# A change to a kernel

A Trainium2 kernel in Tile for eight cores. Each change is traced through the code before it is run; then its result is given, and at the end why.

## The inputs

From the reference program:

~~~python
D_MODEL = 2048
BATCH = 1
SEQ = 256
DEPTH = 1
GDN_HEADS = 8
GDN_DK = 128
GDN_DV = 128
GDN_CONV = 4
GDN_CHUNK = 64
FOX_HEADS = 8
FOX_DH = 128
FOX_BLOCK = 128
MEM_LEN = 256
MEM_HEADS = 4
MEM_DH = 256
D_FF = 4 * D_MODEL
N_BRANCH = 3
EPS = 1e-6
GDN_QK = GDN_HEADS * GDN_DK
GDN_V = GDN_HEADS * GDN_DV
GDN_QKV = 2 * GDN_QK + GDN_V
FOX_W = FOX_HEADS * FOX_DH
MEM_W = MEM_HEADS * MEM_DH
IN_SPLITS = (GDN_QKV, GDN_V, GDN_HEADS, GDN_HEADS, FOX_W, FOX_W, FOX_W, FOX_HEADS, MEM_W, N_BRANCH * D_MODEL)
D_IN = 2 * GDN_QK + 2 * GDN_V + 2 * GDN_HEADS + 3 * FOX_W + FOX_HEADS + MEM_W + N_BRANCH * D_MODEL
kernel_name = "hybrid_gdn_fox_memory_block"
_drawn_inputs = setup_float32
def setup_float32(seed: int = 0) -> dict:
    key = jax.random.key(0)
    ks = jax.random.split(key, 24)
    L, D = DEPTH, D_MODEL
    nrm = lambda k, shape, fan_in: jax.random.normal(k, shape, jnp.float32) * (fan_in ** -0.5)
    gain = lambda k, shape: 1.0 + 0.02 * jax.random.normal(k, shape, jnp.float32)
    a_log = jnp.log(jax.random.uniform(ks[5], (L, GDN_HEADS), jnp.float32, 1.0, 16.0))
    dt = jnp.exp(jax.random.uniform(ks[6], (L, GDN_HEADS), jnp.float32, np.log(1e-3), np.log(1e-1)))
    dt_bias = dt + jnp.log(-jnp.expm1(-dt))
    return {
        "x": jax.random.normal(ks[0], (BATCH, SEQ, D), jnp.float32),
        "mem": jax.random.normal(ks[1], (BATCH, MEM_LEN, D), jnp.float32),
        "g_mix": gain(ks[2], (L, D)),
        "w_in": nrm(ks[3], (L, D, D_IN), D),
        "conv_w": nrm(ks[4], (L, GDN_CONV, GDN_QKV), GDN_CONV),
        "a_log": a_log,
        "dt_bias": dt_bias,
        "gdn_norm_g": gain(ks[7], (L, GDN_DV)),
        "fox_b_f": jax.random.uniform(ks[8], (L, FOX_HEADS), jnp.float32, 1.0, 4.0),
        "fox_q_norm": gain(ks[9], (L, FOX_DH)),
        "fox_k_norm": gain(ks[10], (L, FOX_DH)),
        "g_mem": gain(ks[11], (L, D)),
        "w_mem_kv": nrm(ks[12], (L, D, 2 * MEM_W), D),
        "mem_q_norm": gain(ks[13], (L, MEM_DH)),
        "mem_k_norm": gain(ks[14], (L, MEM_DH)),
        "w_up_gdn": nrm(ks[15], (L, GDN_V, D), GDN_V),
        "w_up_fox": nrm(ks[16], (L, FOX_W, D), FOX_W),
        "w_up_mem": nrm(ks[17], (L, MEM_W, D), MEM_W),
        "w_out": nrm(ks[18], (L, D, D), D),
        "g_mlp": gain(ks[19], (L, D)),
        "w_ff1": nrm(ks[20], (L, D, D_FF), D),
        "w_ff2": nrm(ks[21], (L, D_FF, D), D_FF),
    }
def setup_float32(seed=0):
    import zlib
    import numpy as np
    out = dict(_drawn_inputs(seed))
    spreads = {}
    factors = {'g_mix': 4.197,
     'gdn_norm_g': 8.0,
     'fox_q_norm': 8.0,
     'fox_k_norm': 8.0,
     'g_mem': 8.0,
     'mem_q_norm': 8.0,
     'mem_k_norm': 8.0,
     'g_mlp': 3.354}
    for name, (base, spread) in spreads.items():
        noise = np.random.default_rng([zlib.crc32(name.encode()), seed]).standard_normal(out[name].shape)
        drawn = base * np.exp(spread * noise) if base else spread * noise
        out[name] = __import__('jax').numpy.asarray(drawn.astype(out[name].dtype))
    for name, factor in factors.items():
        out[name] = (out[name] * factor).astype(out[name].dtype)
    return out
def setup_inputs():
    return {k: jnp.asarray(v).astype(jnp.bfloat16) for k, v in setup_float32(0).items()}
~~~

## The kernel

This version passes the check below. Parts that the changes do not touch are left out, as marked.

~~~python
import numpy as np
import ml_dtypes
import concourse.bass as bass
from concourse import mybir
from concourse.replica_groups import get_hbm_peer
AF = mybir.ActivationFunctionType
ALU = mybir.AluOpType
AX = mybir.AxisListType
BF = mybir.dt.bfloat16
F32 = mybir.dt.float32
ALL = ("core_a", "core_b", "hbm")
EPS = 1e-6
# ... lines 13 to 34 left out
        J, I = i[:, None], i[None, :]
        b[:, 3 + l] = (I // (2 * w) == J // (2 * w)) & ((I // w) % 2 == 1) & ((J // w) % 2 == 0)
    return f, b.astype(ml_dtypes.bfloat16)
def kernel(tc, ins, outs):
    nc = tc.nc
    V, S, G, T, D = nc.vector, nc.scalar, nc.gpsimd, nc.tensor, nc.sync
# ... lines 41 to 43 left out
    btab_d = nc.inline_tensor(btab_np, name="btab")
# ... lines 45 to 47 left out
    with tc.sbuf_pool(name="sb", bufs=1) as sb, tc.psum_pool(name="pb", bufs=3) as pb, \
            tc.psum_pool(name="pg", bufs=3) as pg, tc.psum_pool(name="po", bufs=2) as po:
        def st(shape, dt, name, **kw):
            return sb.tile(shape, dt, name=name, **kw)
        def big(name):
            return pb.tile([128, 512], F32, name=name, tag="big")
        def chain(name, shape=None, dt=F32):
            return pg.tile(shape or [128, 512], dt, name=name, tag="chain")
# ... lines 56 to 62 stand in the diff
            if len(loads) >= window:
                tc.add_manual_dep(i, loads[-window].name, dep_sync, reason="load window")
            loads.append(i)
        pid = D.partition_id()
        par = pid % 2
        mine, theirs = par * 1024, 1024 - par * 1024
        hp = (pid // 2) * 256
        pidT = T.partition_id()
        own = (pidT % 2) * 128
        oth = 128 - own
        def rows_of(src, r0, n, c0, w):
            return src[bass.ds(r0, n), bass.ds(c0, w)].rearrange("(a p) f -> p a f", p=128)
        win, wkv = ins["w_in"][0], ins["w_mem_kv"][0]
        btab = st([128, 10, 128], BF, "btab")
# ... lines 77 to 112 stand in the diff
        ld(ftab[:], ftab_d[:, :, :])
        ld(btab[:, 1:, :], btab_d[:, 1:, :])
        mt = st([128, 2, 1024], BF, "mt", tag="mt")
        ld(mt[:], ins["mem"][0][:, bass.ds(mine, 1024)].rearrange("(t p) f -> p t f", p=128))
        Wm = st([128, 8, 3, 256], BF, "Wm", tag="wm")
        ld(Wm[:, :, 1, :], rows_of(wkv, mine, 1024, hp, 256))
        ld(Wm[:, :, 0, :], rows_of(win, mine, 1024, hp + 7192, 256))
        ld(Wm[:, :, 2, :], rows_of(wkv, mine, 1024, hp + 1024, 256))
        Wz = st([128, 8, 4, 256], BF, "Wz", tag="wz")
        for j, c0 in enumerate((3072, 6160, 4112, 5136)):
# ... lines 123 to 130 stand in the diff
            for i, r0 in enumerate((mine, theirs)):
                ld(Wg[b][:, 8 * i:8 * i + 8, :], rows_of(win, r0, 1024, pid * 256 + (8216 + 2048 * b), 256))
        def load_ff1(j, tag):
            t = st([128, 8, 1024], BF, f"W1{j}", tag=tag)
            for i in range(4):
                r0 = 1024 * j + 256 * i
                ld(t[:, 2 * i:2 * i + 2, :], ins["w_ff1"][0, r0:r0 + 256, :].rearrange("(a p) f -> p a f", p=128))
# ... lines 138 to 147 stand in the diff
            return tc.collective(replica_groups=[list(range(8))], shared_outs=[t[:] for t in bufs], sems=n)
        def gather(cc, sems, dst, src, a2a=False):
            sem = sems.pop(0)
            pat = dict(rearrange="R p S f -> S p R f") if a2a else dict(repeat="R p f -> S p R f")
            inc = cc.remote_dma_broadcast_einops(dst, src, remote_sem=sem, **pat)
            cc.wait_inc(sem, inc, acquire=[dst])
        def swap(cc, sems, pairs):
            use = [sems.pop(0) for _ in pairs]
            for arm in tc.SwitchCoreId([mybir.EngineType.Pool], n=128):
                p = get_hbm_peer(arm.pa)
                for sem, (dst, src) in zip(use, pairs):
# ... lines 159 to 166 stand in the diff
            onesf = st([128, 128], F32, "onesf")
            V.memset(onesf[:], 1.0)
# ... lines 169 to 171 left out
            def powr(dst, src, scale, eps, e=-0.5):
                n = src.shape[-1]
                G.tensor_scalar(dst, src, scale, eps, op0=ALU.mult, op1=ALU.add)
# ... lines 175 to 180 stand in the diff
                T.transpose(ps[:], src[:], btab[:n, 0, :n])
                V.tensor_copy(dst, ps[:])
            def transposed(src, dst, g0, name):
                for i in range(2):
                    ps = chain(f"tp{name}{i}", [128, 4, 256], BF)
                    for kb in range(4):
                        for tt in range(2):
                            c = (4 * i + kb) * 128
# ... lines 189 to 202 stand in the diff
                             start=kb == 0, stop=kb == 7)
# ... lines 204 to 242 stand in the diff
            for tt in range(2):
                T.matmul(rbp[:, tt * 128:tt * 128 + 128], lhsT=rst[:, tt:tt + 1].to_broadcast([128, 128]),
# ... lines 245 to 278 stand in the diff
            V.tensor_reduce(s6[:].rearrange("p t c -> p (t c)"), s24[:].rearrange("p t c h -> p (t c) h"), axis=AX.X, op=ALU.add)
            sv = st([128, 2, 3], F32, "sv")
            V.tensor_tensor(sv[:], s6[:], rx.unsqueeze(2).to_broadcast([128, 2, 3]), op=ALU.mult)
            beta = st([128, 2], F32, "beta")
            sp = st([128, 2, 2], F32, "sp")
            V.tensor_scalar(sp[:, :, 0], sv[:, :, 1], hbf[:, 1:2], None, op0=ALU.add)
            V.tensor_scalar(sp[:, :, 1], sv[:, :, 2], hbf[:, 2:3], -1.0, op0=ALU.add, op1=ALU.mult)
# ... lines 286 to 288 left out
            S.activation(ea[:], hbf[:, 0:1], AF.Exp)
            S.activation(ab[:], ab[:], AF.Exp, scale=-1.0)
            S.activation(ab[:], ab[:], AF.Ln, bias=1.0)
            V.scalar_tensor_tensor(sp[:], sp[:], 0.0, ab[:], op0=ALU.max, op1=ALU.add)
            gd = st([128, 2], F32, "gd")
            V.tensor_scalar(gd[:], sp[:, :, 0], ea[:], -1.0, op0=ALU.mult, op1=ALU.mult)
            spf = sp[:, :, 1]
# ... lines 296 to 309 stand in the diff
                return ps
            for w, act in ((1, MT), (0, XT)):
                ps = chain(f"mqk{w}")
                for tt in range(2):
                    proj_n(act, lambda kb: Wm[:, kb, w, :], 256, tt, ps[:, tt * 256:tt * 256 + 256])
                d = mS[:, 512 * w:512 * w + 512]
                S.copy(d[:, 0:256], ps[:, 0:256])
                V.tensor_copy(d[:, 256:512], ps[:, 256:512])
# ... lines 318 to 349 stand in the diff
                             start=True, stop=True)
            nq = st([128, 4], F32, "nq")
            V.tensor_scalar(nq[:], nqk[:], 4 * EPS, None, op0=ALU.add)
            r2b = st([128, 2], F32, "r2b")
            V.reciprocal(r2b[:], nq[:, 0:2])
            V.tensor_tensor(r2b[:], r2b[:], beta[:], op=ALU.mult)
# ... lines 356 to 358 left out
            kq = chain("kq", [128, 3, 128])
# ... lines 360 to 366 left out
            swap(cc, sems, [(zvR[:], zvS[:]), (fR[:], fS[:])])
# ... lines 368 to 380 left out
            for l in range(1, 7):
                for tt in range(2):
# ... lines 383 to 390 left out
                    n = st([128, 2, 128], BF, f"TN{l}{tt}", tag=f"TN{tt}", bufs=2)
                    lo = 0 if l < 6 else 1
                    V.tensor_tensor(n[:, lo:, :], t[:, lo:, :], ps[:, lo:2, :], op=ALU.subtract)
                    TA[tt] = n
            BT = st([128, 128], BF, "BT")
# ... lines 396 to 402 stand in the diff
            vtp = small("vtp", [128, 2, 128], BF)
            for tt in range(2):
                T.transpose(vtp[:, tt, :], v2[:, tt * 128:tt * 128 + 128], ident)
# ... lines 406 to 408 left out
            fp = small("fp", [128, 3, 128])
            T.matmul(fp[:, 0, :], lhsT=spf[:, 0:1].to_broadcast([128, 128]), rhs=Up, start=True, stop=True)
# ... lines 411 to 419 left out
            for tt in range(2):
# ... lines 421 to 425 left out
                for j in range(2):
                    S.activation(junk[:, :128], f[:, 128 * j:128 * j + 128], AF.Square, scale=rx[:, tt:tt + 1],
                                 accum_out=fst[:, tt, j:j + 1])
                v = st([128, 128], BF, f"Vf{tt}")
                S.activation(v[:], ps[:, 128:256], AF.Copy, scale=rx[:, tt:tt + 1])
                Vf.append(v)
                t = st([128, 128], F32, f"zt{tt}")
                S.activation(t[:], ps[:, 0:128], AF.Tanh, scale=hr[:, tt, :])
# ... lines 434 to 440 stand in the diff
            V.tensor_tensor(fr[:], fr[:], rx.unsqueeze(2).to_broadcast([128, 2, 2]), op=ALU.mult)
            ftp = small("ftp", [128, 2, 256], BF)
            for tt in range(2):
                fn = st([128, 2, 128], BF, f"fn{tt}")
# ... lines 445 to 458 stand in the diff
                p = st([128, n], BF, "p" + name)
                V.tensor_scalar(p[:], e[:], sm[:], None, op0=ALU.mult)
                return p
            ptp = small("ptp", [128, 3, 128], BF)
            for tt in range(2):
                n = 128 * (tt + 1)
                lp = small(f"lp{tt}", [128, 256])
                T.matmul(lp[:, :n], lhsT=fqT[:, tt * 128:tt * 128 + 128], rhs=fkT[:, :n], start=True, stop=True)
                lg = st([128, n], F32, f"lg{tt}")
                V.tensor_tensor(lg[:], lp[:, :n], fb[:, tt:2 * tt + 1, :].rearrange("p a f -> p (a f)"), op=ALU.add)
# ... lines 469 to 472 left out
            V.tensor_copy(fPT[:], ptp[:])
            fo = small("fo", [128, 256])
# ... lines 475 to 499 stand in the diff
                Vm.append(v)
            mr = st([128, 4], F32, "mr")
            powr(mr[:], mst[:], 1.0 / 256, EPS)
            V.tensor_tensor(mr[:], mr[:], rst[:], op=ALU.mult)
            mT = []
# ... lines 505 to 511 stand in the diff
                t = st([128, 2, 256], BF, f"mT{w}")
                if w == 0:
                    for h in range(2):
                        V.tensor_scalar(t[:, h, :], tp[:, h, :], gmm[:, h:h + 1], None, op0=ALU.mult)
                else:
                    S.copy(t[:], tp[:])
                mT.append(t)
            mpp = small("mpp", [128, 2, 256], BF)
# ... lines 520 to 533 left out
            gather(cc, sems, OT[2][:], omT[:])
# ... lines 535 to 540 left out
            def delta_out(tt):
# ... lines 542 to 544 left out
                else:
                    T.matmul(oa[:], lhsT=PT[:, 2, :], rhs=Z[:, 0, :], start=True, stop=False)
                    T.matmul(oa[:], lhsT=PT[:, 1, :], rhs=Z[:, 1, :], start=False, stop=True)
                c = slice(tt, tt + 1)
                S.activation(junk[:, :128], oa[:], AF.Square, accum_out=ost[:, c])
                V.scalar_tensor_tensor(ost[:, c], ost[:, c], 1.0 / 128, eq[:, c], op0=ALU.mult, op1=ALU.add)
                G.tensor_tensor(orr[:, c], ost[:, c], cst[:, 0:1], op=ALU.pow)
                og = st([128, 128], BF, f"og{tt}")
                V.scalar_tensor_tensor(og[:], oa[:], orr[:, c], zs[tt][:], op0=ALU.mult, op1=ALU.mult)
# ... lines 554 to 560 stand in the diff
            R1 = st([128, 128], BF, "R1")
            V.tensor_tensor(R1[:], Vr[:, 1, :], bz[:], op=ALU.subtract)
            z1 = chain("z1", [128, 128])
            T.matmul(z1[:], lhsT=TA[1][:, 1, :], rhs=R1[:], start=True, stop=True)
# ... lines 565 to 571 stand in the diff
                    ps = big(f"g{b}{cb}")
                    for kb in range(16):
                        T.matmul(ps[:, :256], lhsT=Wg[b][:, kb, cb * 128:cb * 128 + 128], rhs=XT[:, kb, :], start=kb == 0, stop=kb == 15)
                    p = st([128, 256], F32, f"gp{b}{cb}", tag=("ctk", "ctq")[cb])
                    V.tensor_tensor(p[:], ps[:, :256], rbc[:], op=ALU.mult)
                    t = st([128, 256], BF, f"gt{b}{cb}")
                    S.activation(t[:], p[:], AF.Tanh, scale=0.5)
                    gt[b, cb] = t
            xraw = st([128, 2, 256], BF, "xraw")
            ps = small("xrp", [128, 2, 256], BF)
            for kb in range(2):
# ... lines 583 to 611 stand in the diff
                        for r in range(8):
                            T.matmul(ps[:, cb * 128:cb * 128 + 128], lhsT=Wu[b][:, r, cb * 128:cb * 128 + 128],
                                     rhs=OT[b][:, r, hs] if b else OA[h][:, r, :], start=r == 0, stop=r == 7)
                    for cb in range(2):
                        V.scalar_tensor_tensor((acc if b == 1 else tmp)[:, cb, :], gt[b, cb][:, hs], 1.0,
                                               ps[:, cb * 128:cb * 128 + 128], op0=ALU.add, op1=ALU.mult)
# ... lines 618 to 624 stand in the diff
                for cb in range(2):
                    for kb in range(16):
                        T.matmul(ps[:, cb * 128:cb * 128 + 128], lhsT=Wo[:, kb, cb * 128:cb * 128 + 128],
# ... lines 628 to 638 stand in the diff
            sqs = st([128, 2], F32, "sqs")
            V.tensor_copy(sqs[:], sqp[:])
# ... lines 641 to 647 stand in the diff
            rr2 = st([128, 2], F32, "rr2")
            V.tensor_reduce(rr2[:], SQr[:].rearrange("p r f -> p f r"), axis=AX.X, op=ALU.add)
            V.tensor_scalar(rr2[:], rr2[:], 1.0 / 2048, EPS, op0=ALU.mult, op1=ALU.add)
            V.reciprocal(rr2[:], rr2[:])
            x2n = st([128, 2, 256], F32, "x2n", tag="fR")
            for h in range(2):
                xp = small(f"x2p{h}", [128, 256])
# ... lines 655 to 658 left out
            for h in range(2):
                for hbk in range(8):
                    if hbk % 4 == 0:
                        ps = big(f"f1{h}{hbk}")
                    o = (hbk % 4) * 128
                    for kb in range(16):
# ... lines 665 to 687 stand in the diff
                        gather(cc, sems, FO0[:], fin[:].rearrange("p c f -> p (c f)"))
                        D.dma_start(out=out[0, 0:128, :], in_=FO0[:].rearrange("p s f -> p (s f)"))
                    if h == 1 and c:
                        lo = 0 if c == 1 else c
                        F = FO1[c - 1]
                        gather(cc, sems, F[:], fin[:, lo:c + 1, :].rearrange("p c f -> p (c f)"))
                        D.dma_start(out=orows[:, :, lo * 64:c * 64 + 64], in_=F[:])
~~~

## The check

Each version is built for the chip and then run in the instruction-level simulator with its race detector on. The run must end, and the outputs must be finite and agree with the reference within bounds. A version can fail by a data race, a semaphore race, a deadlock, NaN or inf, wrong values, a read of memory that it has not written, or a refusal by the build. The simulator fills memory that was never written with NaN and refuses most reads of bytes that still belong to an earlier tile. Tile gives a tile its slot at its first write; tiles of one tag take their slots in the order in which the code first writes them, while other ready work may be reordered; a deadlock over slots is found when the kernel is built.

## Change 1, to the kernel above

~~~diff
--- before.py
+++ after.py
@@ -56,7 +56,7 @@
         def small(name, shape=None, dt=F32):
             return po.tile(shape or [128, 512], dt, name=name, tag="small")
         loads = []
-        def ld(out_, in_, window=3):
+        def ld(out_, in_, window=2):
             i = D.dma_start(out=out_, in_=in_).ins
             if loads:
                 tc.add_manual_dep(i, loads[-1].name, dep_order, reason="load order")
@@ -77,36 +77,36 @@
         ftab = st([128, 4, 128], F32, "ftab")
         ident = btab[:, 0, :]
         rows = [st([8, 128], BF, f"rows{i}") for i in range(3)]
-        rowb = st([21, 128], BF, "rowb")
-        xt = st([128, 2, 2, 1024], BF, "xt", tag="xt")
+        rowb = st([9, 128], BF, "rowb")
+        rowc = st([4, 3, 128], BF, "rowc")
+        xt = [st([128, 2, 1024], BF, f"xt{i}", tag=f"xt{i}") for i in range(2)]
         Wqkv = st([128, 8, 3, 256], BF, "Wqkv", tag="wa")
         w24 = st([128, 8, 24], BF, "w24")
         S.dma_start(out=btab[:, 0:1, :], in_=btab_d[:, 0:1, :])
         gm3 = ins["g_mix"][0]
         D.dma_start(out=rows[0][:], in_=gm3[bass.ds(mine, 1024)].rearrange("(a f) -> a f", f=128))
         for tt in range(2):
-            ld(xt[:, 0, tt, :], ins["x"][0, tt * 128:tt * 128 + 128, bass.ds(mine, 1024)])
-        ld(Wqkv[:, :, 0, :], rows_of(win, mine, 1024, hp + 1024, 256))
+            ld(xt[0][:, tt, :], ins["x"][0, tt * 128:tt * 128 + 128, bass.ds(mine, 1024)])
         for o, c0, n in ((0, 4096, 16), (16, 7184, 8)):
             D.dma_start(out=w24[:, :, o:o + n],
                         in_=win[bass.ds(mine, 1024), c0:c0 + n].rearrange("(a p) f -> p a f", p=128))
+        D.dma_start(out=rowc[:],
+                    in_=ins["conv_w"][0].rearrange("k (s f) -> k s f", s=3)[:, :, bass.ds(pid * 128, 128)])
+        ld(Wqkv[:, :, 0, :], rows_of(win, mine, 1024, hp + 1024, 256))
+        D.dma_start(out=rows[2][:], in_=ins["g_mem"][0][bass.ds(mine, 1024)].rearrange("(a f) -> a f", f=128))
+        ld(Wqkv[:, :, 1, :], rows_of(win, mine, 1024, hp, 256))
+        ld(Wqkv[:, :, 2, :], rows_of(win, mine, 1024, hp + 2048, 256))
         D.dma_start(out=rows[1][:], in_=gm3[bass.ds(theirs, 1024)].rearrange("(a f) -> a f", f=128))
         for tt in range(2):
-            ld(xt[:, 1, tt, :], ins["x"][0, tt * 128:tt * 128 + 128, bass.ds(theirs, 1024)])
-        D.dma_start(out=rows[2][:], in_=ins["g_mem"][0][bass.ds(mine, 1024)].rearrange("(a f) -> a f", f=128))
-        ld(Wqkv[:, :, 1, :], rows_of(win, mine, 1024, hp, 256))
-        for s in range(3):
-            D.dma_start(out=rowb[4 * s:4 * s + 4, :],
-                        in_=ins["conv_w"][0, :, bass.ds(pid * 128 + s * 1024, 128)])
-        ld(Wqkv[:, :, 2, :], rows_of(win, mine, 1024, hp + 2048, 256))
+            ld(xt[1][:, tt, :], ins["x"][0, tt * 128:tt * 128 + 128, bass.ds(theirs, 1024)])
         hot = st([128, 8], F32, "hot")
         D.dma_start(out=hot[:], in_=eye_d[bass.ds(pid, 1), :].to_broadcast([128, 8]))
-        S.dma_start(out=rowb[12:13, :], in_=ins["gdn_norm_g"][:, :])
-        S.dma_start(out=rowb[13:14, :], in_=ins["fox_q_norm"][:, :])
-        S.dma_start(out=rowb[14:15, :], in_=ins["fox_k_norm"][:, :])
-        S.dma_start(out=rowb[15:17, :], in_=ins["mem_q_norm"][0].rearrange("(a f) -> a f", f=128))
-        S.dma_start(out=rowb[17:19, :], in_=ins["mem_k_norm"][0].rearrange("(a f) -> a f", f=128))
-        S.dma_start(out=rowb[19:21, :], in_=ins["g_mlp"][0].rearrange("(a f) -> a f", f=128))
+        S.dma_start(out=rowb[0:1, :], in_=ins["gdn_norm_g"][:, :])
+        S.dma_start(out=rowb[1:2, :], in_=ins["fox_q_norm"][:, :])
+        S.dma_start(out=rowb[2:3, :], in_=ins["fox_k_norm"][:, :])
+        S.dma_start(out=rowb[3:5, :], in_=ins["mem_q_norm"][0].rearrange("(a f) -> a f", f=128))
+        S.dma_start(out=rowb[5:7, :], in_=ins["mem_k_norm"][0].rearrange("(a f) -> a f", f=128))
+        S.dma_start(out=rowb[7:9, :], in_=ins["g_mlp"][0].rearrange("(a f) -> a f", f=128))
         hb = st([128, 3], BF, "hb")
         for j, k in enumerate(("a_log", "dt_bias", "fox_b_f")):
             S.dma_start(out=hb[:, j:j + 1], in_=ins[k][:, :].to_broadcast([128, 1]))
@@ -123,8 +123,6 @@
             ld(Wz[:, :, j, :], rows_of(win, mine, 1024, hp + c0, 256))
         xs = st([128, 2, 256], BF, "xs")
         D.dma_start(out=xs[:], in_=ins["x"][0][:, bass.ds(pid * 256, 256)].rearrange("(t p) f -> p t f", p=128))
-        gz = st([128, 128], BF, "gz")
-        S.dma_start(out=gz[:], in_=ins["gdn_norm_g"][:, :].to_broadcast([128, 128]))
         Wg = [None] * 3
         for b in (1, 2, 0):
             Wg[b] = st([128, 16, 256], BF, f"Wg{b}", tag=f"f{b}")
@@ -138,10 +136,13 @@
             return t
         OT = [None] + [st([128, 8, 256], BF, f"OT{b}", tag=f"ot{b}") for b in (1, 2)]
         OA = [st([128, 8, 128], BF, f"OA{h}", tag=f"oa{h}") for h in range(2)]
-        scR = st([128, 2, 24], F32, "scR")
+        scR = st([128, 50], F32, "scR")
         kR = st([128, 256], BF, "kR")
         qvR = st([128, 2, 256], BF, "qvR")
-        mR = st([128, 1282], F32, "mR", tag="mR")
+        mR = st([128, 1024], F32, "mR", tag="mR")
+        mvR = st([128, 258], F32, "mvR")
+        YT = st([128, 2, 8, 256], BF, "YT")
+        X2 = st([128, 2, 8, 256], BF, "X2")
         zvR = st([128, 2, 256], BF, "zvR")
         fR = st([128, 2, 256], F32, "fR", tag="fR")
         def collective(bufs, n):
@@ -159,8 +160,8 @@
                     cc.remote_dma(dst, src, remote_sem=sem, pid=p.peer_pid, routing_id=p.peer_routing_id,
                                   dma_engine_mask=p.peer_dma_mask)
             for sem, (dst, _) in zip(use, pairs):
-                cc.wait_inc(sem, bin(p.peer_dma_mask).count("1"), acquire=[dst])
-        with collective([OT[1], OT[2], *OA, scR, kR, qvR, mR, zvR, fR], 10) as cc:
+                cc.wait_inc(sem, bin(p.peer_dma_mask).count("1"), acquire=[dst], expected_ns=2000)
+        with collective([OT[1], OT[2], *OA, scR, kR, qvR, mR, mvR, zvR, fR, YT, X2], 15) as cc:
             sems = list(cc.sems)
             ones = st([128, 128], BF, "ones")
             V.memset(ones[:], 1.0)
@@ -175,6 +176,11 @@
                 o = 0 if e < 0 else 4
                 G.tensor_tensor(dst, dst, cst[:, o:o + n], op=ALU.pow)
             gx = st([128, 24], F32, "gx")
+            warm = st([128, 512], BF, "warm", tag="ctv")
+            V.memset(warm[:], 0.0)
+            wp = small("wp")
+            for _ in range(9):
+                T.matmul(wp[:], lhsT=warm[:, 0:128], rhs=warm[:], start=True, stop=True)
             def gcols(src, dst, name):
                 n = src.shape[0]
                 ps = small("gp" + name, [128, n], BF)
@@ -189,14 +195,20 @@
                             T.transpose(ps[:, kb, tt * 128:tt * 128 + 128], src[:, tt, c:c + 128], ident)
                     d = dst[:, 4 * i:4 * i + 4, :]
                     g = gx[:, g0 + 4 * i:g0 + 4 * i + 4]
-                    if i == 0:
-                        V.tensor_tensor(d, ps[:], g.unsqueeze(2).to_broadcast([128, 4, 256]), op=ALU.mult)
-                    else:
-                        for kb in range(4):
+                    for kb in range(4):
+                        if kb % 2 == 0:
+                            V.tensor_scalar(d[:, kb, :], ps[:, kb, :], g[:, kb:kb + 1], None, op0=ALU.mult)
+                        else:
                             S.activation(d[:, kb, :], ps[:, kb, :], AF.Copy, scale=g[:, kb:kb + 1])
             XT = st([128, 16, 256], BF, "XT", tag="xT")
             gcols(rows[0], gx[:, 0:8], "a")
-            transposed(xt[:, 0], XT[:, 0:8, :], 0, "x0")
+            transposed(xt[0], XT[:, 0:8, :], 0, "x0")
+            scS = st([128, 50], F32, "scS")
+            junk = st([128, 1024], BF, "junk")
+            jund = st([128, 1024], BF, "jund", tag="MT")
+            S.activation(junk[:], xt[0][:, 0, :], AF.Square, accum_out=scS[:, 48:49])
+            V.scalar_tensor_tensor(jund[:], xt[0][:, 1, :], 1.0, xt[0][:, 1, :], op0=ALU.mult, op1=ALU.mult,
+                                   accum_out=scS[:, 49:50])
             def proj_t(j, off, ps):
                 for kb in range(8):
                     T.matmul(ps[:, :256], lhsT=Wqkv[:, kb, j, bass.ds(off, 128)], rhs=XT[:, kb, :],
@@ -204,39 +216,40 @@
                 return ps
             def add_t(ps, rec):
                 T.matmul(ps, lhsT=ident, rhs=rec, start=False, stop=True, skip_group_check=True)
-            kS = st([128, 256], BF, "kS")
-            S.copy(kS[:], proj_t(0, oth, chain("kP"))[:, :256])
             sc = small("sc", [128, 2, 24])
             for tt in range(2):
                 for kb in range(8):
                     T.matmul(sc[:, tt, :], lhsT=XT[:, kb, tt * 128:tt * 128 + 128], rhs=w24[:, kb, :],
                              start=kb == 0, stop=kb == 7)
-            scS = st([128, 2, 24], F32, "scS")
-            V.tensor_copy(scS[:], sc[:])
+            V.tensor_copy(scS[:, 0:48], sc[:].rearrange("p t c -> p (t c)"))
+            swap(cc, sems, [(scR[:], scS[:])])
+            kS = st([128, 256], BF, "kS", tag="kS")
+            S.copy(kS[:], proj_t(0, oth, chain("kP"))[:, :256])
             kps = proj_t(0, own, big("kps"))
-            swap(cc, sems, [(kR[:], kS[:]), (scR[:], scS[:])])
+            swap(cc, sems, [(kR[:], kS[:])])
             qvS = st([128, 2, 256], BF, "qvS")
             S.copy(qvS[:, 0, :], proj_t(1, oth, chain("qP"))[:, :256])
             V.tensor_copy(qvS[:, 1, :], proj_t(2, oth, chain("vP"))[:, :256])
             qps = proj_t(1, own, big("qps"))
             vps = proj_t(2, own, big("vps"))
-            ssq = st([128, 2, 2], F32, "ssq")
-            junk = st([128, 1024], BF, "junk")
-            for i in range(2):
-                for tt in range(2):
-                    S.activation(junk[:], xt[:, i, tt, :], AF.Square, accum_out=ssq[:, tt, i:i + 1])
             swap(cc, sems, [(qvR[:], qvS[:])])
-            gcols(rows[1], gx[:, 8:16], "b")
-            gcols(rows[2], gx[:, 16:24], "m")
-            gc = st([128, 21], F32, "gc")
+            gc = st([128, 9], F32, "gc")
             gcols(rowb, gc[:], "r")
+            cw = small("cw", [128, 3, 4], BF)
+            for j in range(3):
+                T.transpose(cw[:, j, :], rowc[:, j, :], btab[:4, 0, :4])
+            cwf = st([128, 12], F32, "cwf")
+            V.tensor_copy(cwf[:], cw[:].rearrange("p a f -> p (a f)"))
+            dw = st([128, 12, 128], BF, "dw")
+            G.tensor_tensor(dw[:], btab[:, 0:1, :].to_broadcast([128, 12, 128]),
+                            cwf[:].unsqueeze(2).to_broadcast([128, 12, 128]), op=ALU.mult)
             gqk = st([128, 1], F32, "gqk")
-            V.tensor_scalar(gqk[:], gc[:, 13:14], gc[:, 14:15], 128.0 ** -0.5, op0=ALU.mult, op1=ALU.mult)
+            V.tensor_scalar(gqk[:], gc[:, 1:2], gc[:, 2:3], 128.0 ** -0.5, op0=ALU.mult, op1=ALU.mult)
             gmm = st([128, 2], F32, "gmm")
-            V.tensor_tensor(gmm[:], gc[:, 15:17], gc[:, 17:19], op=ALU.mult)
+            V.tensor_tensor(gmm[:], gc[:, 3:5], gc[:, 5:7], op=ALU.mult)
             V.tensor_scalar(gmm[:], gmm[:], 256.0 ** -0.5, None, op0=ALU.mult)
             rst = st([128, 4], F32, "rst")
-            V.tensor_tensor(rst[:, 0:2], ssq[:, :, 0], ssq[:, :, 1], op=ALU.add)
+            V.tensor_tensor(rst[:, 0:2], scS[:, 48:50], scR[:, 48:50], op=ALU.add)
             powr(rst[:, 0:2], rst[:, 0:2], 1.0 / 2048, EPS)
             rx, rm = rst[:, 0:2], rst[:, 2:4]
             rbp = small("rbp", [128, 256])
@@ -245,34 +258,26 @@
                          rhs=ftab[:, 0, :], start=True, stop=True)
             rbc = st([128, 256], F32, "rbc")
             V.tensor_copy(rbc[:], rbp[:])
-            def conv_silu(ps, row, name):
-                cp = st([128, 259], F32, "cp" + name, tag="cp" + name)
-                V.memset(cp[:, 0:3], 0.0)
+            def conv_silu(ps, j, name):
+                cp = st([128, 260], BF, "cp" + name)
+                G.memset(cp[:, 0:3], 0.0)
                 V.tensor_tensor(cp[:, 3:259], ps[:, :256], rbc[:], op=ALU.mult)
-                c = st([128, 256], F32, "cv" + name, tag="cv" + name)
-                if name == "v":
-                    G.tensor_scalar(c[:], cp[:, 0:256], gc[:, row:row + 1], None, op0=ALU.mult)
-                    for i in range(1, 4):
-                        m = st([128, 256], F32, f"cm{i}", tag="cm")
-                        G.tensor_scalar(m[:], cp[:, i:i + 256], gc[:, row + i:row + i + 1], None, op0=ALU.mult)
-                        G.tensor_tensor(c[:], c[:], m[:], op=ALU.add)
-                else:
-                    V.tensor_scalar(c[:], cp[:, 0:256], gc[:, row:row + 1], None, op0=ALU.mult)
-                    for i in range(1, 4):
-                        V.scalar_tensor_tensor(c[:], cp[:, i:i + 256], gc[:, row + i:row + i + 1], c[:], op0=ALU.mult, op1=ALU.add)
+                c = chain("cv" + name)
+                for i in range(4):
+                    T.matmul(c[:, :256], lhsT=dw[:, 4 * j + i, :], rhs=cp[:, i:i + 256], start=i == 0, stop=i == 3)
                 t = st([128, 256], F32, "ct" + name, tag="ct" + name)
-                S.activation(t[:], c[:], AF.Tanh, scale=0.5)
-                o = st([128, 256], BF, "cs" + name)
-                V.scalar_tensor_tensor(o[:], t[:], 1.0, c[:], op0=ALU.add, op1=ALU.mult)
+                S.activation(t[:], c[:, :256], AF.Tanh, scale=0.5)
+                o = st([128, 256], BF, "cs" + name, tag="cs" + name)
+                V.scalar_tensor_tensor(o[:], t[:], 1.0, c[:, :256], op0=ALU.add, op1=ALU.mult)
                 return o
             add_t(kps[:, :256], kR[:])
-            k2 = conv_silu(kps, 4, "k")
+            k2 = conv_silu(kps, 1, "k")
             hbf = st([128, 3], F32, "hbf")
             V.tensor_copy(hbf[:], hb[:])
             hr = st([128, 2, 1], F32, "hr")
             V.tensor_scalar(hr[:, :, 0], rx, 0.5, None, op0=ALU.mult)
             s24 = st([128, 2, 3, 8], F32, "s24")
-            V.tensor_tensor(s24[:].rearrange("p t c h -> p t (c h)"), scS[:], scR[:], op=ALU.add)
+            V.tensor_tensor(s24[:].rearrange("p t c h -> p (t c h)"), scS[:, 0:48], scR[:, 0:48], op=ALU.add)
             V.tensor_tensor(s24[:].rearrange("p t c h -> p (t c) h"), s24[:].rearrange("p t c h -> p (t c) h"),
                             hot[:].unsqueeze(1).to_broadcast([128, 6, 8]), op=ALU.mult)
             s6 = st([128, 2, 3], F32, "s6")
@@ -296,14 +301,30 @@
             S.activation(beta[:], sv[:, :, 0], AF.Tanh, scale=0.5)
             V.tensor_scalar(beta[:], beta[:], 0.5, 0.5, op0=ALU.mult, op1=ALU.add)
             Up = ftab[:, 1, :]
-            gm = st([128, 2, 128], F32, "gm")
+            gm = st([128, 2, 128], F32, "gm", tag="gm")
             for tt in range(2):
                 V.tensor_scalar(gm[:, tt, :], ftab[:, 2, :], gd[:, tt:tt + 1], None, op0=ALU.mult)
+            dp = small("dp", [128, 3, 128])
+            T.matmul(dp[:, 0, :], lhsT=gm[:, 0, :], rhs=Up, start=True, stop=True)
+            T.matmul(dp[:, 1, :], lhsT=gm[:, 1, :], rhs=Up, start=True, stop=True)
+            T.matmul(dp[:, 2, :], lhsT=gm[:, 0, :], rhs=onesf[:], start=True, stop=False)
+            T.matmul(dp[:, 2, :], lhsT=gd[:, 1:2].to_broadcast([128, 128]), rhs=Up, start=False, stop=True)
+            dte = st([128, 3, 128], F32, "dte")
+            S.activation(dte[:], dp[:], AF.Exp)
+            dts = st([128, 2, 128], F32, "dts")
+            V.tensor_tensor(dts[:], dte[:, 0:2, :], btab[:, 1:2, :].to_broadcast([128, 2, 128]), op=ALU.mult)
+            V.tensor_tensor(dte[:, 0:2, :], dte[:, 0:2, :], btab[:, 2:3, :].to_broadcast([128, 2, 128]), op=ALU.mult)
+            add_t(qps[:, :256], qvR[:, 0, :])
+            q2 = conv_silu(qps, 0, "q")
+            add_t(vps[:, :256], qvR[:, 1, :])
+            v2 = conv_silu(vps, 2, "v")
             MT = st([128, 8, 256], BF, "MT", tag="MT")
+            gcols(rows[2], gx[:, 16:24], "m")
             transposed(mt, MT[:], 16, "m")
-            mS = st([128, 1282], F32, "mS", tag="mS")
-            for tt in range(2):
-                S.activation(junk[:], mt[:, tt, :], AF.Square, accum_out=mS[:, 1280 + tt:1281 + tt])
+            mS = st([128, 1024], F32, "mS", tag="xt0")
+            mvS = st([128, 258], F32, "mvS")
+            for tt in range(2):
+                S.activation(junk[:], mt[:, tt, :], AF.Square, accum_out=mvS[:, 256 + tt:257 + tt])
             def proj_n(act, rhs, n, tt, ps):
                 for kb in range(8):
                     T.matmul(ps[:, :n], lhsT=act[:, kb, tt * 128:tt * 128 + 128], rhs=rhs(kb), start=kb == 0, stop=kb == 7)
@@ -318,32 +339,22 @@
             ps = chain("mvP")
             for tt in range(2):
                 proj_n(MT, lambda kb: Wm[:, kb, 2, bass.ds(oth, 128)], 128, tt, ps[:, tt * 128:tt * 128 + 128])
-            S.copy(mS[:, 1024:1280], ps[:, 0:256])
-            add_t(qps[:, :256], qvR[:, 0, :])
-            add_t(vps[:, :256], qvR[:, 1, :])
-            dp = small("dp", [128, 3, 128])
-            T.matmul(dp[:, 0, :], lhsT=gm[:, 0, :], rhs=Up, start=True, stop=True)
-            T.matmul(dp[:, 1, :], lhsT=gm[:, 1, :], rhs=Up, start=True, stop=True)
-            T.matmul(dp[:, 2, :], lhsT=gm[:, 0, :], rhs=onesf[:], start=True, stop=False)
-            T.matmul(dp[:, 2, :], lhsT=gd[:, 1:2].to_broadcast([128, 128]), rhs=Up, start=False, stop=True)
-            dte = st([128, 3, 128], F32, "dte")
-            S.activation(dte[:], dp[:], AF.Exp)
-            q2 = conv_silu(qps, 0, "q")
-            swap(cc, sems, [(mR[:], mS[:])])
-            v2 = conv_silu(vps, 8, "v")
-            dts = st([128, 2, 128], F32, "dts")
-            dti = st([128, 2, 128], F32, "dti")
-            V.tensor_tensor(dts[:], dte[:, 0:2, :], btab[:, 1:2, :].to_broadcast([128, 2, 128]), op=ALU.mult)
-            V.tensor_tensor(dti[:], dte[:, 0:2, :], btab[:, 2:3, :].to_broadcast([128, 2, 128]), op=ALU.mult)
+            S.copy(mvS[:, 0:256], ps[:, 0:256])
+            ps = small("mvO")
+            for tt in range(2):
+                proj_n(MT, lambda kb: Wm[:, kb, 2, bass.ds(own, 128)], 128, tt, ps[:, tt * 128:tt * 128 + 128])
+            mvo = st([128, 256], F32, "mvo")
+            V.tensor_copy(mvo[:], ps[:, 0:256])
+            swap(cc, sems, [(mR[:], mS[:]), (mvR[:], mvS[:])])
             zvS = st([128, 2, 256], BF, "zvS")
-            fS = st([128, 2, 256], F32, "fS", tag="fS")
+            fS = st([128, 2, 256], F32, "fS", tag="mt")
             for tt in range(2):
                 ps = proj_n(XT, lambda kb: Wz[:, kb, :, bass.ds(oth, 128)], 512, tt, big(f"zP{tt}"))
                 V.tensor_copy(zvS[:, tt, :], ps[:, 0:256])
                 S.copy(fS[:, tt, :], ps[:, 256:512])
             nqk = small("nqk", [128, 4])
             for idx, a in ((0, k2), (2, q2)):
-                sq = st([128, 256], BF, f"sq{idx}")
+                sq = st([128, 256], BF, f"sq{idx}", tag=f"sq{idx}")
                 S.activation(sq[:], a[:], AF.Square)
                 for tt in range(2):
                     T.matmul(nqk[:, idx + tt:idx + tt + 1], lhsT=sq[:, tt * 128:tt * 128 + 128], rhs=ones[:, 0:1],
@@ -396,7 +407,7 @@
             PT = st([128, 3, 128], BF, "PT")
             V.scalar_tensor_tensor(BT[:], kk[:, 2, :], r2b[:, 0:1], dte[:, 2, :], op0=ALU.mult, op1=ALU.mult)
             for tt in range(2):
-                V.scalar_tensor_tensor(PT[:, tt, :], kq[:, tt, :], r2b[:, tt:tt + 1], dti[:, tt, :], op0=ALU.mult, op1=ALU.mult)
+                V.scalar_tensor_tensor(PT[:, tt, :], kq[:, tt, :], r2b[:, tt:tt + 1], dte[:, tt, :], op0=ALU.mult, op1=ALU.mult)
             V.scalar_tensor_tensor(PT[:, 2, :], kq[:, 2, :], r2b[:, 0:1], dte[:, 2, :], op0=ALU.mult, op1=ALU.mult)
             rinv = st([128, 2], F32, "rinv")
             powr(rinv[:], nq[:, 0:2], 0.25, 0.0, e=0.5)
@@ -434,7 +445,6 @@
                 z = st([128, 128], F32, f"zz{tt}")
                 V.tensor_scalar(z[:], ps[:, 0:128], hr[:, tt, :], None, op0=ALU.mult)
                 V.scalar_tensor_tensor(z[:], t[:], 1.0, z[:], op0=ALU.add, op1=ALU.mult)
-                G.tensor_tensor(z[:], z[:], gz[:], op=ALU.mult)
                 zs.append(z)
             fr = st([128, 2, 2], F32, "fr")
             powr(fr[:].rearrange("p a b -> p (a b)"), fst[:].rearrange("p a b -> p (a b)"), 1.0 / 128, EPS)
@@ -445,14 +455,14 @@
                 for j in range(2):
                     V.tensor_scalar(fn[:, j, :], fraw[tt][:, 128 * j:128 * j + 128], fr[:, tt, j:j + 1], None, op0=ALU.mult)
                     T.transpose(ftp[:, j, tt * 128:tt * 128 + 128], fn[:, j, :], ident)
-            fqT = st([128, 256], BF, "fqT")
-            fkT = st([128, 256], BF, "fkT")
+            fqT = st([128, 256], BF, "fqT", tag="fqT")
+            fkT = st([128, 256], BF, "fkT", tag="fkT")
             V.tensor_scalar(fqT[:], ftp[:, 0, :], gqk[:], None, op0=ALU.mult)
             S.copy(fkT[:], ftp[:, 1, :])
             def softmax(lg, n, name):
                 mx = st([128, 1], F32, "mx" + name)
                 V.tensor_reduce(mx[:], lg, axis=AX.X, op=ALU.max, negate=True)
-                e = st([128, n], F32, "e" + name)
+                e = st([128, n], F32, "e" + name, tag="ef1" if name[0] == "f" else "e" + name)
                 sm = st([128, 1], F32, "sm" + name)
                 S.activation(e[:], lg, AF.Exp, bias=mx[:], accum_out=sm[:])
                 V.reciprocal(sm[:], sm[:])
@@ -475,25 +485,22 @@
             T.matmul(fo[:, 0:128], lhsT=Vf[0][:], rhs=fPT[:, 0, :], start=True, stop=True)
             T.matmul(fo[:, 128:256], lhsT=Vf[0][:], rhs=fPT[:, 1, :], start=True, stop=False)
             T.matmul(fo[:, 128:256], lhsT=Vf[1][:], rhs=fPT[:, 2, :], start=False, stop=True)
-            obT = st([128, 256], BF, "obT")
+            obT = st([128, 256], BF, "obT", tag="obT")
             S.copy(obT[:], fo[:])
             gather(cc, sems, OT[1][:], obT[:])
-            V.tensor_tensor(rm, mS[:, 1280:1282], mR[:, 1280:1282], op=ALU.add)
+            V.tensor_tensor(rm, mvS[:, 256:258], mvR[:, 256:258], op=ALU.add)
             powr(rm, rm, 1.0 / 2048, EPS)
             mst = st([128, 4], F32, "mst")
             mraw = mS[:, 0:1024].rearrange("p (a f) -> p a f", a=4)
             for w in (1, 0):
                 d = slice(512 * w, 512 * w + 512)
-                G.tensor_tensor(mraw[:, 2 * w:2 * w + 2, :].rearrange("p a f -> p (a f)"), mS[:, d], mR[:, d], op=ALU.add)
+                V.tensor_tensor(mraw[:, 2 * w:2 * w + 2, :].rearrange("p a f -> p (a f)"), mS[:, d], mR[:, d], op=ALU.add)
                 for tt in range(2):
                     S.activation(junk[:, :256], mraw[:, 2 * w + tt, :], AF.Square, scale=rst[:, 2 * w + tt:2 * w + tt + 1],
                                  accum_out=mst[:, 2 * w + tt:2 * w + tt + 1])
             Vm = []
-            ps = small("mvO")
-            for tt in range(2):
-                proj_n(MT, lambda kb: Wm[:, kb, 2, bass.ds(own, 128)], 128, tt, ps[:, tt * 128:tt * 128 + 128])
-            va = st([128, 256], F32, "va")
-            V.tensor_tensor(va[:], ps[:, 0:256], mR[:, 1024:1280], op=ALU.add)
+            va = st([128, 256], F32, "va", tag="gm")
+            V.tensor_tensor(va[:], mvo[:], mvR[:, 0:256], op=ALU.add)
             for tt in range(2):
                 v = st([128, 128], BF, f"Vm{tt}")
                 S.activation(v[:], va[:, tt * 128:tt * 128 + 128], AF.Copy, scale=rm[:, tt:tt + 1])
@@ -505,7 +512,7 @@
             for w in range(2):
                 tp = small(f"mtp{w}", [128, 2, 256], BF)
                 for tt in range(2):
-                    n = st([128, 256], BF, f"mn{w}{tt}")
+                    n = st([128, 256], BF, f"mn{w}{tt}", tag="mn", bufs=2)
                     V.tensor_scalar(n[:], mraw[:, 2 * w + tt, :], mr[:, 2 * w + tt:2 * w + tt + 1], None, op0=ALU.mult)
                     for h in range(2):
                         T.transpose(tp[:, h, tt * 128:tt * 128 + 128], n[:, h * 128:h * 128 + 128], ident)
@@ -554,7 +561,7 @@
                 otp = chain(f"otp{tt}", [128, 128], BF)
                 T.transpose(otp[:], og[:], ident)
                 oaT = st([128, 128], BF, f"oaT{tt}")
-                V.tensor_copy(oaT[:], otp[:])
+                V.tensor_scalar(oaT[:], otp[:], gc[:, 0:1], None, op0=ALU.mult)
                 gather(cc, sems, OA[tt][:], oaT[:])
             bz = chain("bz", [128, 128])
             T.matmul(bz[:], lhsT=BT[:], rhs=Z[:, 0, :], start=True, stop=True)
@@ -565,7 +572,8 @@
             V.tensor_copy(Z[:, 1, :], z1[:])
             delta_out(0)
             delta_out(1)
-            transposed(xt[:, 1], XT[:, 8:16, :], 8, "x1")
+            gcols(rows[1], gx[:, 8:16], "b")
+            transposed(xt[1], XT[:, 8:16, :], 8, "x1")
             gt = {}
             for b in (1, 2, 0):
                 for cb in range(2):
@@ -583,29 +591,25 @@
                 for tt in range(2):
                     T.transpose(ps[:, kb, tt * 128:tt * 128 + 128], xs[:, tt, kb * 128:kb * 128 + 128], ident)
             S.copy(xraw[:], ps[:])
-        Wut = st([128, 24, 256], BF, "Wut", tag="wm")
-        Wu = [Wut[:, 8 * b:8 * b + 8, :] for b in range(3)]
-        for b, k in ((1, "w_up_fox"), (2, "w_up_mem"), (0, "w_up_gdn")):
-            ld(Wu[b], ins[k][0].rearrange("(a p) f -> p a f", p=128))
-        Wo = st([128, 16, 256], BF, "Wo", tag="wo")
-        for i in range(2):
-            ld(Wo[:, 8 * i:8 * i + 8, :], ins["w_out"][0, 1024 * i:1024 * i + 1024, :].rearrange("(a p) f -> p a f", p=128))
-        W1 = [load_ff1(0, "wa"), load_ff1(1, "wz")]
-        W2 = []
-        for j in range(4):
-            t = st([128, 2, 2048], BF, f"W2{j}", tag=("f1", "f2", "f0", "wm")[j])
+            Wut = st([128, 24, 256], BF, "Wut", tag="wm")
+            Wu = [Wut[:, 8 * b:8 * b + 8, :] for b in range(3)]
+            for b, k in ((1, "w_up_fox"), (2, "w_up_mem"), (0, "w_up_gdn")):
+                ld(Wu[b], ins[k][0].rearrange("(a p) f -> p a f", p=128))
+            Wo = st([128, 16, 256], BF, "Wo", tag="wo")
             for i in range(2):
-                ld(t[:, i, :], ins["w_ff2"][0, 256 * j + 128 * i:256 * j + 128 * i + 128, :])
-            W2.append(t)
-        YT = st([128, 2, 8, 256], BF, "YT", tag="xt")
-        X2 = st([128, 2, 8, 256], BF, "X2", tag="xT")
-        with collective([YT, X2], 4) as cc:
-            sems = list(cc.sems)
+                ld(Wo[:, 8 * i:8 * i + 8, :], ins["w_out"][0, 1024 * i:1024 * i + 1024, :].rearrange("(a p) f -> p a f", p=128))
+            W1 = [load_ff1(0, "wa"), load_ff1(1, "wz")]
+            W2 = []
+            for j in range(4):
+                t = st([128, 2, 2048], BF, f"W2{j}", tag=("f1", "f2", "f0", "wm")[j])
+                for i in range(2):
+                    ld(t[:, i, :], ins["w_ff2"][0, 256 * j + 128 * i:256 * j + 128 * i + 128, :])
+                W2.append(t)
             for h in range(2):
                 hs = slice(h * 128, h * 128 + 128)
-                yb = st([128, 2, 128], BF, f"yb{h}")
-                acc = st([128, 2, 128], F32, f"ya{h}", tag="cvk")
-                tmp = st([128, 2, 128], F32, f"yt{h}", tag="cvq")
+                yb = st([128, 2, 128], BF, f"yb{h}", tag=("csk", "csq")[h])
+                acc = st([128, 2, 128], F32, f"ya{h}", tag="ctk")
+                tmp = st([128, 2, 128], F32, f"yt{h}", tag="ctq")
                 for b in (1, 2, 0):
                     ps = big(f"u{b}{h}")
                     for cb in range(2):
@@ -618,7 +622,7 @@
                     if b != 1:
                         V.tensor_tensor((yb if b == 0 else acc)[:], acc[:], tmp[:], op=ALU.add)
                 gather(cc, sems, YT[:, h], yb[:].rearrange("p a f -> p (a f)"))
-            x2 = st([128, 2, 2, 128], F32, "x2", tag="fS")
+            x2 = st([128, 2, 2, 128], F32, "x2", tag="mt")
             sqp = small("sqp", [128, 2])
             for h in range(2):
                 ps = big(f"wo{h}")
@@ -628,11 +632,11 @@
                                  rhs=YT[:, h, kb // 2, (kb % 2) * 128:(kb % 2) * 128 + 128], start=kb == 0, stop=kb == 15)
                 V.scalar_tensor_tensor(x2[:, h, :, :], ps[:, :256].rearrange("p (a f) -> p a f", a=2), 0.5,
                                        xraw[:, :, h * 128:h * 128 + 128], op0=ALU.mult, op1=ALU.add)
-                hh = st([128, 2, 128], BF, f"hh{h}")
+                hh = st([128, 2, 128], BF, f"hh{h}", tag=("sq0", "sq2")[h])
                 for cb in range(2):
-                    V.tensor_scalar(hh[:, cb, :], x2[:, h, cb, :], gc[:, 19 + cb:20 + cb], None, op0=ALU.mult)
+                    V.tensor_scalar(hh[:, cb, :], x2[:, h, cb, :], gc[:, 7 + cb:8 + cb], None, op0=ALU.mult)
                 gather(cc, sems, X2[:, h], hh[:].rearrange("p a f -> p (a f)"))
-                s2 = st([128, 2, 128], BF, f"s2{h}")
+                s2 = st([128, 2, 128], BF, f"s2{h}", tag=("kS", "obT")[h])
                 S.activation(s2[:], x2[:, h, :, :], AF.Square)
                 for cb in range(2):
                     T.matmul(sqp[:, h:h + 1], lhsT=s2[:, cb, :], rhs=ones[:, 0:1], start=cb == 0, stop=cb == 1)
@@ -641,7 +645,7 @@
         SQr = st([128, 8, 2], F32, "SQr")
         PR = st([128, 8, 8, 64], BF, "PR", tag="wo")
         FO0 = st([128, 8, 256], BF, "FO0", tag="ot1")
-        FO1 = [st([128, 8, n], BF, f"FO1{i}", tag=("mt", "MT", "ot2")[i]) for i, n in enumerate((128, 64, 64))]
+        FO1 = [st([128, 8, n], BF, f"FO1{i}", tag=("MT", "ot2", "xt1")[i]) for i, n in enumerate((128, 64, 64))]
         with collective([SQr, PR, FO0, *FO1], 13) as cc:
             sems = list(cc.sems)
             gather(cc, sems, SQr[:], sqs[:])
@@ -665,23 +669,23 @@
                         T.matmul(ps[:, o:o + 128], lhsT=W1[kb // 8][:, kb % 8, hbk * 128:hbk * 128 + 128],
                                  rhs=X2[:, h, kb // 2, (kb % 2) * 128:(kb % 2) * 128 + 128], start=kb == 0, stop=kb == 15)
                     if hbk % 4 == 3:
-                        r = st([128, 512], F32, f"rl{h}{hbk}", tag=("mS", "mR")[hbk // 4])
+                        r = st([128, 512], F32, f"rl{h}{hbk}", tag=("xt0", "mR")[hbk // 4])
                         S.activation(r[:], ps[:], AF.Relu)
                         V.tensor_tensor(HT[h][:, hbk - 3:hbk + 1, :].rearrange("p a f -> p (a f)"), r[:], r[:], op=ALU.mult)
             for h in range(2):
-                fin = st([128, 4, 64], BF, f"fin{h}")
+                fin = st([128, 4, 64], BF, f"fin{h}", tag=("fqT", "fkT")[h])
                 orows = out[0, h * 128:h * 128 + 128, :].rearrange("p (s f) -> p s f", s=8)
                 for c in range(4):
                     ps = big(f"f2{h}{c}")
                     for j in range(8):
                         rhs = W2[j // 2][:, j % 2, :].rearrange("p (s c f) -> p s c f", s=8, c=4)[:, :, c, :]
                         T.matmul(ps[:], lhsT=HT[h][:, j, :], rhs=rhs, start=j == 0, stop=j == 7)
-                    pbf = st([128, 8, 64], BF, f"pbf{h}{c}", tag=("cpk", "cpq", "cpv")[(4 * h + c) % 3])
+                    pbf = st([128, 8, 64], BF, f"pbf{h}{c}", tag=("ef1", "em0", "em1")[(4 * h + c) % 3])
                     S.copy(pbf[:, 0:4, :].rearrange("p a f -> p (a f)"), ps[:, 0:256])
                     V.tensor_copy(pbf[:, 4:8, :].rearrange("p a f -> p (a f)"), ps[:, 256:512])
                     P = PR[:, h * 4 + c]
                     gather(cc, sems, P, pbf[:], a2a=True)
-                    s = st([128, 64], F32, f"sm{h}{c}")
+                    s = st([128, 64], F32, f"sm{h}{c}", tag="sm", bufs=2)
                     V.tensor_reduce(s[:], P.rearrange("p r f -> p f r"), axis=AX.X, op=ALU.add)
                     V.scalar_tensor_tensor(fin[:, c, :], s[:], rr2[:, h:h + 1], x2n[:, h, c * 64:c * 64 + 64], op0=ALU.mult, op1=ALU.add)
                     if h == 0 and c == 3:
~~~

### Trace

1. The hunks in order, without judgement.
 - `ld` window 3 to 2.
 - `rowb` 21 to 9 rows, new `rowc` [4,3,128], `xt` split into tags `xt0`/`xt1`, loads reordered, `gz` removed.
 - `scR` [128,50], `mR` 1024 columns, new `mvR`, and `YT`/`X2` moved into the first collective, with 15 semaphores and `expected_ns`.
 - `warm`/`wp` matmuls.
 - `transposed` alternates V and S.
 - Sums of squares go into `scS[:, 48:50]`, with scratch `jund` on tag `MT`.
 - Swaps reordered; `cwf` and `dw` added; `gc` renumbered.
 - Convolution becomes four matmuls into a `chain` bank.
 - `dp` block and q/v convolutions moved earlier. `mS` on tag `xt0`, `mvS`, `mvo`, `fS` on `mt`.
 - `dti` dropped. Gain `gc[:, 0:1]` applied at `oaT`.
 - Many tags shared. The weight loads and the up/out stage moved inside the first collective. `FO1` tags changed.

2. Semaphores. Swaps pop sc 1, k 1, qv 1, m+mv 2, zv+f 2, which is 7. Gathers pop `OT[1]`, `OT[2]`, `OA` twice, `YT` twice, `X2` twice, which is 8. The total of 15 matches `collective([...], 15)`. Every pop is a distinct semaphore, so no increment of one transfer meets another's wait. The second collective uses 1 + 8 + 1 + 3 = 13.

3. Are `YT` and `X2` safe from a fast peer? Formerly they reused the memory of `xt` and `xT`, and a new collective stood between. Now `st([128, 2, 8, 256], BF, "YT")` carries no shared tag and is listed in `shared_outs` of the first collective. No earlier tile owns those bytes.

4. `scS` before its swap: columns 0:48 come from `V.tensor_copy(scS[:, 0:48], ...)`, 48 from the S square of token tile 0, 49 from the V product of tile 1. All 50 are written ahead of `swap(cc, sems, [(scR[:], scS[:])])`. The peer has opposite parity, so its `mine` half is the other 1024 features, and `scS[:, 48:50] + scR[:, 48:50]` is the full sum per token tile. The accumulator is F32.

5. `mvS`: columns 0:256 by `S.copy(mvS[:, 0:256], ...)`, 256 and 257 by the squares of `mt`. `mS` columns: w=1 fills 512:1024, w=0 fills 0:512. Nothing unwritten is sent. `va` adds `mvo` (own columns, own features) to `mvR[:, 0:256]` (the peer's `oth`, which are these same columns), as the old `mR[:, 1024:1280]` did.

6. Does V overwrite `mS` while the outgoing DMA still reads it? The in-place add moved from G to V. `acquire=[dst]` covers only the incoming buffer. Even on G, queue order would not have ordered the DMA, since a DMA finishes apart from its issuer. The ordering has to come from Tile tracking `src` as a read of the transfer and making the later write wait. That is its write-after-read tracking, and it does not depend on which engine writes.

7. Convolution. `rowc[k, s, :]` is `conv_w[0, k, 1024 s + 128 pid + f]`, the same elements as old row `4*s + k`. `cw[:, j, :]` holds 4 two-byte elements at byte 8j, so the transpose writes whole aligned words, which is the condition the Trainium skill gives on its PSUM page for elements landing at their own addresses. `dw[:, 4*j + i, :]` is a diagonal of tap i in section j. Taps are bf16 already, so the diagonal is exact. For j=1 (k), i=0 reads `cp[:, 0:256]`, i=3 reads 3:259; columns 0:3 are zeroed by G, 3:259 by V, and column 259 is never read. q uses j=0 and v uses j=2, matching old rows 0, 4, 8. `cp` is now rounded to bf16, a relative error near 2^-9, followed by F32 accumulation; the old result was rounded to bf16 as well.

8. Operand rules. `V.scalar_tensor_tensor(o, t, 1.0, c[:, :256])` has one PSUM input. G's `dw` product has SBUF operands only. `gc` has 9 columns: an odd transpose zeroes only the next half-word of its own bank, beyond what is copied.

9. PSUM conflict in `transposed`: V reads kb 0 and 2, S reads kb 1 and 3 of one 2 KiB bank. These would collide if simultaneous. Tile serializes two engines on the same bank of one tensor. The `chain` tile of the convolution is read by S, then by V, which needs `t`.

10. PSUM slots. `big`: `kps`, `qps`, `vps` fill three slots; `zP0` follows both add-ins and convolutions. `chain`: `kP`, `qP`, `vP`, `cvk`, `cvq`, `cvv`, then `tpm0`; each is freed by readers that need no later chain tile. `small`: `wp` has no reader but ends with its ninth matmul; `dp` needs `gd`, hence the first swap, which precedes it; `mvO` is freed by the copy to `mvo`. No cycle appears.

11. SBUF tags in code order.
 - `xt0`: `xt[0]`, `mS`, `rl`.
 - `mt`: `mt`, `fS`, `x2`.
 - `MT`: `jund`, `MT`, `FO10`; `MT`'s last read is now the early `mvO`.
 - `ctv`: `warm`, then `ctv`.
 - `gm`: `gm`, `va`.
 - `csk`: `k2`, `yb0`. `csq`: `q2`, `yb1`. `sq0`/`sq2`: then `hh`. `kS`/`obT`: then `s2`.
 - `ef1`: the fox `e` tiles, then `pbf`.

 Each later tile's first write comes after the earlier tile's last use in code, and no earlier reader waits on a later tile.

12. Load chain: with window 2 each load waits for the one two before it. `Wut` waits for `Wm`, whose last reader is `mvO`; `W1` for `Wqkv`/`Wz`; `W2[0:3]` for the gates; `W2[3]` for `Wut`, read by the up projections, which need gathers on Pool and no later D load. The chain ends without a loop.

13. Gain indices: `gc` 0 gdn, 1 and 2 fox, 3:5 and 5:7 memory, 7:9 mlp. `gqk`, `gmm`, `hh` and `oaT` use exactly these. `oaT` has dv on partitions, so a per-partition gain is right. `gx[:, 16:24]` and `gx[:, 8:16]` are filled just before their `transposed` calls. In `dte`, `dts` is formed before the in-place mask, and `PT` reads the masked copy as it read `dti`.

14. Space: additions are about 23.5 KB (`YT` + `X2` 16384, `dw` 3072, `mvR`, `mvS`, `mvo`, `rowc`); removals (`mS`, part of `mR`, `fS`, `cv*`, `cm`, `dti`, shared tags) nearly equal them. Net growth is some tens of bytes. Some tiles are in left-out lines, so the total cannot be formed.

15. Weighing. No certain fault was found. The riskiest new access is V's in-place add into `mS` after its swap, closed by Tile's tracking of the transfer's source. Lesser doubts are the accumulator on V's `scalar_tensor_tensor`, the `expected_ns` keyword and the bf16 `cp`. The forecast is a pass.

Verdict before the run: it passes the check (chance of passing: 80 in 100).

### Result

The version passed the check.

## Why change 1 passed

A near version deadlocked:

~~~text
concourse.bass_interp.DeadlockException: Deadlock detected!
Tile jund_238 (needed by I-240, InstTensorScalarPtr from kernel.py::209) is waiting for a slot of tag 'mt' of pool 'sb' (bufs=1); all of that tag's slots are held by mt_148.
Tile zP0_1176 (needed by I-1177, InstMatmult from kernel.py::324) is waiting for a slot of tag 'big' of pool 'pb' (bufs=3); all of that tag's slots are held by kps_400, qps_560, vps_569.
Tile Wut_2021 (needed by I-2022, InstDMACopy from kernel.py::60) is waiting for a slot of tag 'wm' of pool 'sb' (bufs=1); all of that tag's slots are held by Wm_150.
[cut]
~~~

From that version to this one (the hunks that bear on the fault; 7 others are left out):

~~~diff
--- before.py
+++ after.py
@@ -205,5 +206,5 @@
             scS = st([128, 50], F32, "scS")
             junk = st([128, 1024], BF, "junk")
-            jund = st([128, 1024], BF, "jund", tag="mt")
+            jund = st([128, 1024], BF, "jund", tag="MT")
             S.activation(junk[:], xt[0][:, 0, :], AF.Square, accum_out=scS[:, 48:49])
             V.scalar_tensor_tensor(jund[:], xt[0][:, 1, :], 1.0, xt[0][:, 1, :], op0=ALU.mult, op1=ALU.mult,
~~~

It could most easily have broken at the scratch tile of the second square: `jund = st([128, 1024], BF, "jund", tag="MT")`. No tile of tag `MT` is written before it, so it takes the free slot. `MT` itself is first written later, by `transposed(mt, MT[:], 16, "m")`.

The near version put `jund` on tag `mt`. `ld(mt[:], ...)` stands earlier in the code, so `mt_148` held the only slot (bufs=1) and would free it only after its transposes and squares. The message names this: `jund_238` (I-240, the V product) waits for `mt`.

The return path is likely the following, since the message is cut. That product also writes `scS[:, 49:50]`, which feeds `rst`, `rbc` and then every `conv_silu`. The transposes of `mt` need a `chain` bank for `tpm0`, which is first written after `cvk`, `cvq` and `cvv`, so they wait for `rbc` and hence for `jund`.

Two printed waits fit as followers: `zP0_1176` finds `kps_400`, `qps_560`, `vps_569` unread by the convolutions, and `Wut_2021` finds `Wm_150` unreleased.

The rule comes from the check's slot-order statement and the message: a tile must not take a one-slot tag whose earlier tile is released only by work that needs an output of the instruction that writes the new tile. The near version was never a program, so no chip is concerned.

The trace in hindsight. Step 11 decided it: "`MT`: `jund`, `MT`, `FO10`" puts `jund` first on its tag, and with step 10's `chain` order it excludes the near version's cycle, though neither traces `jund` through `scS` to the convolutions.

Recounted: semaphores are 7 + 8 = 15 and 1 + 8 + 1 + 3 = 13. Step 14's listed additions sum to 23312 bytes unpadded; its near-balance holds.

Step 6 rests on Tile ordering a remote transfer's source read before the later write, which no printed line shows. Parts of steps 11, 12 and 14 depend on left-out lines.

The pass settles, for the simulator only, the doubts over V's accumulator, `expected_ns` and the bf16 `cp`.

To carry over. When a scratch tile is placed on another tile's one-slot tag, check which of the two is written first in code, and whether the earlier tile's last readers depend, through data or other slots, on what the scratch instruction also produces, such as its accumulator output.
